# A change to a kernel

A Trainium2 kernel in raw Bass. Each change is traced through the code before it is run; then its result is given, and at the end why.

## The inputs

From the reference program:

~~~python
D_MODEL = 1024
BATCH = 1
SEQ = 2048
DEPTH = 2
DEC_BATCH = 1
DEC_SEQ = 32
PAST_LEN = 2048
CHUNK = 64
Q_BLOCK = 128
HEAD_DIM = 64
D_MIX = D_MODEL
A_WIDTH = D_MIX // 2
A_HEADS = A_WIDTH // HEAD_DIM
A_KV_HEADS = A_HEADS // 4
A_GROUP = A_HEADS // A_KV_HEADS
IDX_HEADS = A_HEADS
IDX_DIM = HEAD_DIM
IDX_W_SCALE = (IDX_HEADS * IDX_DIM) ** -0.5
TOPK_MAX = 256
B_WIDTH = D_MIX // 4
B_HEADS = B_WIDTH // HEAD_DIM
C_WIDTH = D_MIX // 4
C_HEADS = C_WIDTH // HEAD_DIM
ROPE_THETA = 10000.0
EPS = 1e-6
_SIZES = (A_WIDTH, A_KV_HEADS * HEAD_DIM, A_KV_HEADS * HEAD_DIM, A_WIDTH,
          IDX_HEADS * IDX_DIM, IDX_DIM, IDX_HEADS,
          B_WIDTH, B_WIDTH, B_WIDTH, B_WIDTH,
          C_WIDTH, C_WIDTH, C_WIDTH, C_WIDTH)
SPLIT_IDX = tuple(int(s) for s in np.cumsum(_SIZES)[:-1])
N_IN = int(sum(_SIZES))
kernel_name = 'hymba_dsa_hgrn2_retention_stream_step'
_drawn_inputs = setup_inputs
def setup_inputs(seed: int = 0) -> dict:
    key = jax.random.key(seed)
    ks = jax.random.split(key, 16)
    nrm = jax.random.normal
    f32 = jnp.float32
    return {
        'x_prompt': nrm(ks[0], (BATCH, SEQ, D_MODEL), f32),
        'x_sample': nrm(ks[1], (DEC_BATCH, DEC_SEQ, D_MODEL), f32),
        'cache_k': nrm(ks[2], (DEPTH, DEC_BATCH, PAST_LEN, A_KV_HEADS, HEAD_DIM), f32),
        'cache_v': nrm(ks[3], (DEPTH, DEC_BATCH, PAST_LEN, A_KV_HEADS, HEAD_DIM), f32),
        'cache_idx_k': nrm(ks[4], (DEPTH, DEC_BATCH, PAST_LEN, IDX_DIM), f32),
        'state_hgrn': 0.5 * nrm(ks[5], (DEPTH, DEC_BATCH, B_HEADS, HEAD_DIM, HEAD_DIM), f32),
        'state_ret': 4.0 * nrm(ks[6], (DEPTH, DEC_BATCH, C_HEADS, HEAD_DIM, HEAD_DIM), f32),
        'norm_g': 1.0 + 0.02 * nrm(ks[7], (DEPTH, D_MODEL), f32),
        'w_in': nrm(ks[8], (DEPTH, D_MODEL, N_IN), f32) * (D_MODEL ** -0.5),
        'q_norm_g': 1.0 + 0.02 * nrm(ks[9], (DEPTH, HEAD_DIM), f32),
        'k_norm_g': 1.0 + 0.02 * nrm(ks[10], (DEPTH, HEAD_DIM), f32),
        'hgrn_lb_logits': 0.5 * nrm(ks[11], (DEPTH, B_WIDTH), f32),
        'hgrn_norm_g': 1.0 + 0.02 * nrm(ks[12], (DEPTH, HEAD_DIM), f32),
        'ret_norm_g': 1.0 + 0.02 * nrm(ks[13], (DEPTH, HEAD_DIM), f32),
        'w_out': nrm(ks[14], (DEPTH, D_MIX, D_MODEL), f32) * (D_MIX ** -0.5),
    }
def setup_inputs(seed=0):
    import zlib
    import numpy as np
    out = dict(_drawn_inputs(seed))
    spreads = {}
    factors = {'q_norm_g': 27.395, 'hgrn_norm_g': 7.044, 'ret_norm_g': 6.365}
    for name, (base, spread) in spreads.items():
        noise = np.random.default_rng([zlib.crc32(name.encode()), seed]).standard_normal(out[name].shape)
        drawn = base * np.exp(spread * noise) if base else spread * noise
        out[name] = __import__('jax').numpy.asarray(drawn.astype(out[name].dtype))
    for name, factor in factors.items():
        out[name] = (out[name] * factor).astype(out[name].dtype)
    return out
~~~

## The kernel

This version passes the check below. Parts that the changes do not touch are left out, as marked.

~~~python
from contextlib import ExitStack
import numpy as np
import concourse.bass as bass
from concourse import mybir
F32 = mybir.dt.float32
BF16 = mybir.dt.bfloat16
F16 = mybir.dt.float16
I32 = mybir.dt.int32
ALU = mybir.AluOpType
ACT = mybir.ActivationFunctionType
AX_X = mybir.AxisListType.X
P = 128
HD = 64
HALF = HD // 2
CHUNK = 64
A_HEADS, KV_HEADS = 8, 2
GRP = A_HEADS // KV_HEADS
EPS = 1e-6
IDX_W_SCALE = (A_HEADS * HD) ** -0.5
WIN = 32
NIT = 24
ACT_COUNTS = 0.45
BIG = 1e30
W_SCALE = 1024.0
# ... lines 25 to 31 stand in the diff
GOFF = {n: sum(w for _, w in GROUPS[:i]) for i, (n, _) in enumerate(GROUPS)}
N_IN = sum(w for _, w in GROUPS)
NG = len(GROUPS)
PJ_BANKS = 4
AX_BANKS = 3
CHAINS = 2
PIECE = 512
ACT_G = {"bqf": 1, "big": 2, "cvg": 3, "aq": 4, "ag": 5}
DVE_G = {"big": 1, "cqk": 2, "cvg": 3, "iq": 4, "kvi": 5, "aq": 6, "ag": 7}
DVE_STEPS = 49
class Steps:
    def __init__(self, eng, sem, base=0):
        self.eng, self.sem, self.base, self.n = eng, sem, base, 0
    def __call__(self, ins):
        self.n += 1
        ins.then_inc(self.sem, 1)
        self.eng.wait_ge(self.sem, self.base + self.n)
def build(nc, xin, cache_k, cache_v, cache_i, st_h, st_r, norm_g, w_in, q_g, k_g, lb_logits, h_g, r_g, w_out,
          c_rope, c_ident, c_causal, c_dmat, c_lrow, c_ksc, c_gt, c_bmask, c_pow,
          xs, k_p, v_p, ik_p, hg_p, rt_p, k_s, v_s, ik_s, hg_s, rt_s):
    DEPTH, D = w_in.shape[0], w_out.shape[3]
    DC = D // P
    SEQ = k_p.shape[1]
    TS = k_s.shape[1]
    PAST = cache_k.shape[2]
    NB = SEQ // P
    NPB = PAST // P
    K_P, K_S = min(256, SEQ // 4), min(256, (PAST + TS) // 4)
    NBLK = NB + 1
    def scratch(name, shape, dt=F32):
        return nc.dram_tensor(name, shape, dt, kind="Internal").ap()
    k16_d = scratch("k16_d", [2, P, SEQ + TS], F16)
    ik16_d = scratch("ik16_d", [2, P, SEQ + TS], F16)
    q16_d, iq16_d = scratch("q16_d", [NBLK, P, 8 * P], F16), scratch("iq16_d", [NBLK, P, 8 * P], F16)
    iw_d, y_d = scratch("iw_d", [NBLK, P, 8]), scratch("y_d", [NBLK, P, D])
    def rows(b):
        return (b * P, P) if b < NB else (SEQ, TS)
    def rows_in(l, r0, T):
        return xs[l, r0:r0 + T, :] if l else xin[r0:r0 + T, :]
    def recurrent_half(l, sem):
        with ExitStack() as ctx:
            def sb(name, shape, dt=F32):
                return ctx.enter_context(nc.sbuf_tensor(f"{name}_{l}", shape, dt))
            wh, wl = sb("w_in_hi", [P, DC * N_IN], F16), sb("w_in_lo", [P, DC * N_IN], F16)
# ... lines 76 to 83 left out
            ng = sb("ng", [P, DC])
# ... lines 85 to 88 left out
            hTh, hTl = sb("hTh", [P, 2, DC, P], F16), sb("hTl", [P, 2, DC, P], F16)
# ... lines 90 to 127 left out
            trh = [t[:].bitcast(F16).rearrange("p (c t) -> p c t", c=DC) for t in TR]
            attv = ATT[:].rearrange("p (c t) -> p c t", c=4)
            consts, states_in, x_in = sem("consts"), sem("states_in"), sem("x_in")
            w_stage_in = [sem(f"w_stage_in{i}") for i in range((W_STAGES + len(SPARE) * DC) // 2)]
            w_hi_ok, w_lo_ok = sem("w_hi_ok"), [sem(f"w_lo_ok{g}") for g in range(NG)]
            chunks = [(g, c) for g in range(NG) for c in range(DC)]
            prep, gains, w_scaled = sem("prep"), sem("gains"), sem("w_scaled")
            x_sq, x_ms, x_rs, xh_ok, xl_ok, xT_ok, hTh_ok, hTl_ok = (sem(n) for n in (
                "x_sq", "x_ms", "x_rs", "xh_ok", "xl_ok", "xT_ok", "hTh_ok", "hTl_ok"))
            proj, act_read, dve_read = sem("proj"), sem("act_read"), sem("dve_read")
            bqfT_ok, bq_copied, ef_ok, f_ok, lf_ok, b_ok, eb_ok, kt_ok, hq_ok = (sem(n) for n in (
                "bqfT_ok", "bq_copied", "ef_ok", "f_ok", "lf_ok", "b_ok", "eb_ok", "kt_ok", "hq_ok"))
            k2t_ok, k2_ok, atth_ok, atth_m = (sem(n) for n in ("k2t_ok", "k2_ok", "atth_ok", "atth_m"))
            rpc_ok, cqkT_ok, cqkT_c, cqs_ok, attr_ok, attr_m = (sem(n) for n in (
                "rpc_ok", "cqkT_ok", "cqkT_c", "cqs_ok", "attr_ok", "attr_m"))
            oh_ok, or_ok, sqo_ok, msoh, rsoh, sh_ok, yb_ok = (sem(n) for n in (
                "oh_ok", "or_ok", "sqo_ok", "msoh", "rsoh", "sh_ok", "yb_ok"))
            rpi_ok, iqT_ok, iqh_ok, iql_ok = sem("rpi_ok"), sem("iqT_ok"), sem("iqh_ok"), sem("iql_ok")
            sqk_ok, msk, rsk_ok, ki_ok, kh_ok, kl_ok, kiT_ok, kiT_c, av_ok = (sem(n) for n in (
                "sqk_ok", "msk", "rsk_ok", "ki_ok", "kh_ok", "kl_ok", "kiT_ok", "kiT_c", "av_ok"))
            sqa_ok, msa, rsa_ok, aq_ok, aqT_ok, qh_ok, ql_ok = (sem(n) for n in (
                "sqa_ok", "msa", "rsa_ok", "aq_ok", "aqT_ok", "qh_ok", "ql_ok"))
            dve_step, even_heads = sem("dve_step"), sem("even_heads")
            st_q, st_iq, st_ki, st_k, st_v, st_y, st_st = (sem(n) for n in (
                "st_q", "st_iq", "st_ki", "st_k", "st_v", "st_y", "st_st"))
            own = list(range(W_STAGES))
            six, seven = (list(range(W_STAGES + DC * i, W_STAGES + DC * i + DC)) for i in range(2))
            stage_of = six + seven + own + six[:4] + six[4:] + seven[:4] + seven[4:] + own + seven[:4] + seven[4:] + own + seven[:4] + own + own
            def weights(g, c, half):
                n0, wd = DC * GOFF[GROUPS[g][0]] + c * GROUPS[g][1], GROUPS[g][1]
                return half[:, n0:n0 + wd]
            def stage(i):
                u, wd = stage_of[i], GROUPS[chunks[i][0]][1]
                if u < W_STAGES:
                    return wst[:, u, 0:wd]
                g, k = SPARE[(u - W_STAGES) // DC], (u - W_STAGES) % DC
                n0 = (DC * GOFF[GROUPS[g][0]]) // 2 + 512 * (k % (DC // 2))
                half = wh if k < DC // 2 else wl
                return half[:].bitcast(F32)[:, n0:n0 + wd]
            def arrived(i):
                return w_stage_in[stage_of[i] // 2], 16 * sum(stage_of[j] // 2 == stage_of[i] // 2 for j in range((i | 1) + 1))
            def last_in(u, i):
                return max((j for j in range(i) if stage_of[j] == u), default=None)
            def staged_over(g):
# ... lines 172 to 178 stand in the diff
            def wait(eng, s, value):
                if isinstance(value, int) and value <= 0:
                    return
                eng.wait_ge(s, value)
            block = ctx.enter_context(nc.Block())
            @block.sync
            def _(sp):
                def load_x(b):
                    r0, T = rows(b)
                    sp.dma_start(x[0:T, :], rows_in(l, r0, T)).then_inc(x_in, 16)
                def store_pairs(dst, b, T, hi, lo, done):
                    for half, src in enumerate((hi, lo)):
                        for kv in range(2):
                            sp.dma_start(dst[b, half * HD:(half + 1) * HD, kv * 4 * T:(kv + 1) * 4 * T],
                                         src[kv * HD:(kv + 1) * HD, :, 0:T]).then_inc(done, 16)
                load_x(0)
                sp.dma_start(ng[:], norm_g[l, :, :]).then_inc(gains, 16)
                for i, (g, c) in enumerate(chunks):
                    if i == DC:
                        for d, s in ((rope[:], c_rope[:, :, :]), (causal[:], c_causal[:, :]), (dmat[:], c_dmat[:, :, :]),
                                     (lrow[:], c_lrow[:, :, :]), (ksc[:], c_ksc[:, :, :]), (gt[:], c_gt[:, :, :]),
                                     (bmask[:], c_bmask[:, :]), (qg[:], q_g[l, :, :]), (kg[:], k_g[l, :, :]),
                                     (hg[:], h_g[l, :, :]), (rg[:], r_g[l, :, :])):
                            sp.dma_start(d, s).then_inc(consts, 16)
                    before = last_in(stage_of[i], i)
                    if before is not None:
                        sp.wait_ge(*low_done(before))
                    sp.dma_start(stage(i), weights(g, c, w_in[l])).then_inc(arrived(i)[0], 16)
                for b in range(NBLK):
                    if b >= 1:
                        sp.wait_ge(ql_ok, b)
                        store_pairs(q16_d, b - 1, P, qh, ql, st_q)
                    r0, T = rows(b)
                    dst_k, dst_v, dst_i = (k_p, v_p, ik_p) if b < NB else (k_s, v_s, ik_s)
                    o0 = r0 if b < NB else 0
                    if b == NB:
                        sp.wait_ge(sh_ok, 2 * NB)
                        for j in range(4):
                            sp.dma_start(hg_p[l, j, :, :], head_square(S2, j)).then_inc(st_st, 16)
                            sp.dma_start(rt_p[l, j, :, :], head_square(R2, j)).then_inc(st_st, 16)
                        sp.wait_ge(st_st, 8 * 16)
# ... lines 220 to 257 left out
            def _(pe):
                mm = nc.tensor.matmul
                def transposes(dst, src, T):
                    for c, s in enumerate(src):
                        last = nc.tensor.transpose(dst[:, c, 0:T], s, ident[0:T, 0:T])
                    return last
                def x_transposes(t):
                    for bank, src in enumerate((xh, xl)):
                        pe.wait_ge(xh_ok if bank == 0 else xl_ok, t + 1)
                        wait(pe, kiT_c if bank == 0 else iql_ok, t)
                        for k in range(DC):
                            last = nc.tensor.transpose(trh[bank][:, k, :], src[:, k * P:(k + 1) * P], identh[:])
                        last.then_inc(xT_ok, 1)
                def project(t, T, par, n, c0=0, c1=DC):
# ... lines 272 to 282 left out
                    if isinstance(t, int) and t == 0:
                        pe.wait_ge(w_lo_ok[g], DC)
                    out = PJ[g % PJ_BANKS][0:T, 0:wd]
                    for c in range(c0, c1):
                        mm(out, hTh[:, par, c, 0:T], weights(g, c, wh), start=(c == 0), stop=False)
                        mm(out, hTh[:, par, c, 0:T], weights(g, c, wl), start=False, stop=False)
                        last = mm(out, hTl[:, par, c, 0:T], weights(g, c, wh), start=False, stop=(c == DC - 1))
                    if c1 == DC:
                        last.then_inc(proj, 1)
                def block_of(t, T, par):
# ... lines 293 to 342 left out
                    transposes(trv[1], [qrp[0:T, c * P:(c + 1) * P] for c in range(4)], T).then_inc(iqT_ok, 1)
                    pe.wait_ge(attr_m, t + 1)
                    pe.wait_ge(sh_ok, 2 * t + 1)
                    pe.wait_ge(yb_ok, 2 * t + 1)
                    recurrence(T, cqs, R2, attr, cv, cks, or_ok)
                    project(t, T, par, "ag", 0, 3)
                    pe.wait_ge(kl_ok, t + 1)
                    for c, s in enumerate((akh[:, 0:P], akh[:, P:2 * P], akl[:, 0:P], akl[:, P:2 * P])):
                        last = nc.tensor.transpose(trh[0][:, c, 0:T], s[0:T, :], identh[0:T, 0:T])
                    last.then_inc(kiT_ok, 1)
                    project(t, T, par, "ag", 3, 5)
                    if T == P:
                        x_transposes(t + 1)
                    project(t, T, par, "ag", 5, DC)
                def query_transposes(t, T):
                    pe.wait_ge(aq_ok, t + 1)
                    transposes(attv, [qrp[0:T, c * P:(c + 1) * P] for c in range(4)], T).then_inc(aqT_ok, 1)
                def recurrence(T, q, state, att, v, kend, done):
                    for p in range(2):
                        mm(OU[0:T, p * P:(p + 1) * P], q[:, p, 0:T], state[:, p, :], start=(p == 0), stop=False)
                    for h in range(4):
                        mm(OU[0:T, h * HD:(h + 1) * HD], att[0:T, h, 0:T], v[0:T, h * HD:(h + 1) * HD],
                           start=False, stop=(h == 3))
                    for p in range(2):
                        ke = kend[0:T, p, :] if len(kend.shape) == 3 else kend[0:T, p * P:(p + 1) * P]
                        last = mm(OU[:, 256 + p * P:256 + (p + 1) * P], ke, v[0:T, p * P:(p + 1) * P], start=True, stop=True)
                    last.then_inc(done, 1)
                pe.wait_ge(prep, 1)
                x_transposes(0)
                block_of(0, P, 0)
                if NB > 2:
                    with pe.Fori(1, NB - 1, 2) as t:
                        block_of(t, P, 1)
                        block_of(t + 1, P, 0)
                block_of(NB - 1, P, 1)
                block_of(NB, TS, 0)
                query_transposes(NB, TS)
            @block.scalar
            def _(act):
                A = nc.scalar.activation
                def split_weights(g0, g1):
# ... lines 384 to 391 stand in the diff
                    A(xh[:].bitcast(BF16), x[:], ACT.Square, accum_out=ssx[:]).then_inc(x_sq, 1)
                def x_high(t):
                    act.wait_ge(x_rs, t + 1)
                    A(xh[:], x[:], ACT.Copy, scale=rsx[:, 0:1]).then_inc(xh_ok, 1)
                def hT_high(t, par):
                    act.wait_ge(xT_ok, 2 * t + 1)
                    A(hTh[:, par], trh[0], ACT.Copy).then_inc(hTh_ok, 1)
                def read_proj(t, n):
                    act.wait_ge(proj, t * NG + GI[n] + 1)
                def block_of(t, T, par):
                    pj = {n: PJ[GI[n] % PJ_BANKS] for n in GI}
                    read_proj(t, "bqf")
                    wait(act, bqfT_ok, t)
                    A(bqf[0:T, :, :], pj["bqf"][0:T, :].rearrange("p (c n) -> p c n", c=4), ACT.Copy, scale=UNSCALE).then_inc(act_read, 1)
                    if isinstance(t, int) and t == 0:
                        split_weights(2, 3)
                    if not isinstance(t, int) or t > 0:
                        query_high(t - 1, P)
                    read_proj(t, "big")
                    wait(act, oh_ok, t)
                    A(bi[0:T, :], pj["big"][0:T, 0:256], ACT.Copy, scale=UNSCALE)
                    wait(act, yb_ok, 2 * t)
                    A(gb[0:T, :], pj["big"][0:T, 256:512], ACT.Tanh, scale=UNSCALE / 2).then_inc(act_read, 1)
                    act.wait_ge(bqfT_ok, t + 1)
                    A(ef[:, :, 0:T], trv[0][:, 2:4, 0:T], ACT.Exp, scale=-1.0).then_inc(ef_ok, 1)
                    A(bqT[:, :, 0:T], trv[0][:, 0:2, 0:T], ACT.Copy).then_inc(bq_copied, 1)
                    if isinstance(t, int) and t == 0:
                        split_weights(3, 4)
                    act.wait_ge(f_ok, t + 1)
                    A(fT[:, :, 0:T], fT[:, :, 0:T], ACT.Ln).then_inc(lf_ok, 1)
                    act.wait_ge(b_ok, t + 1)
                    wait(act, kt_ok, t)
                    wait(act, atth_ok, t)
                    A(qe[:, :, 0:T], bT[:, :, 0:T], ACT.Exp).then_inc(eb_ok, 1)
                    if T > WIN:
                        A(qw[:, :, WIN:T], qw[:, :, WIN:T], ACT.Exp).then_inc(eb_ok, 1)
                    else:
                        A(qw[:, :, 0:T], bT[:, :, 0:T], ACT.Exp).then_inc(eb_ok, 1)
                    for p in range(2):
                        A(k2T[:, p, 0:T], bT[:, p, 0:T], ACT.Exp, scale=-1.0, bias=bT[:, p, T - 1:T])
                        for i in range(T // WIN):
# ... lines 433 to 435 left out
                    if isinstance(t, int) and t == 0:
                        split_weights(4, 6)
# ... lines 438 to 447 left out
                    if isinstance(t, int) and t == 0:
                        split_weights(6, 8)
# ... lines 450 to 468 left out
                    A(iqh[:, :, 0:T], trv[1][:, :, 0:T], ACT.Copy).then_inc(iqh_ok, 1)
                    act.wait_ge(ki_ok, t + 1)
                    A(akh[0:T, :], aki[0:T, :], ACT.Copy).then_inc(kh_ok, 1)
                    act.wait_ge(or_ok, t + 1)
                    act.wait_ge(msoh, 2 * t + 1)
                    A(sqo[0:T, :], OU[0:T, 0:256], ACT.Square).then_inc(sqo_ok, 1)
                    act.wait_ge(kiT_ok, t + 1)
                    wait(act, st_ki, 64 * t)
                    A(kiT[:, :, 0:T], trh[0][:, 0:4, 0:T], ACT.Copy).then_inc(kiT_c, 1)
                    if T == P:
                        hT_high(t + 1, 1 - par)
                    read_proj(t, "ag")
                    wait(act, st_y, 48 * t)
                    A(ga[0:T, :], pj["ag"][0:T, :], ACT.Tanh, scale=UNSCALE / 2).then_inc(act_read, 1)
                def query_high(t, T):
                    act.wait_ge(aqT_ok, t + 1)
                    wait(act, st_q, 64 * t)
                    A(qh[:, :, 0:T], attv[:, :, 0:T], ACT.Copy).then_inc(qh_ok, 1)
                act.wait_ge(prep, 1)
                x_squares(0)
                x_high(0)
                split_weights(0, 1)
                hT_high(0, 0)
                split_weights(1, 2)
                block_of(0, P, 0)
                if NB > 2:
                    with act.Fori(1, NB - 1, 2) as t:
                        block_of(t, P, 1)
                        block_of(t + 1, P, 0)
                block_of(NB - 1, P, 1)
                block_of(NB, TS, 0)
                query_high(NB, TS)
            @block.gpsimd
            def _(pool):
                def rsqrt(src_ok, done, out, in_, value):
                    pool.wait_ge(src_ok, value)
                    nc.gpsimd.tensor_tensor(out, in_, mhalf[0:in_.shape[0], 0:in_.shape[1]], ALU.pow).then_inc(done, 1)
                def block_of(t, T):
                    if T == P:
                        rsqrt(x_ms, x_rs, rsx[:], ssx[:], t + 2)
                    rsqrt(msoh, rsoh, rso[0:T, 0, :], sso[0:T, 0, :], 2 * t + 1)
# ... lines 510 to 527 stand in the diff
                        block_of(t, P)
                block_of(NB, TS)
            @block.vector
            def _(dve):
                V = nc.vector
                def bc(ap, shape, axis):
                    return ap.unsqueeze(axis).broadcast_to(shape)
                def mean_square(step, ss, sq, n, done, width=HD):
                    step(V.tensor_reduce(ss, sq.rearrange("p (h d) -> p h d", h=n), AX_X, ALU.add))
                    V.tensor_scalar(ss, ss, 1.0 / width, EPS, ALU.mult, ALU.add).then_inc(done, 1)
                def rotate(step, t, T, src, dst, nh, read=(), done=()):
                    cos, sin = rope[0:T, t, 0:HALF], rope[0:T, t, HALF:HD]
                    s3 = src.rearrange("p (g d) -> p g d", d=HALF)
                    s4 = src.rearrange("p (h g d) -> p h g d", g=2, d=HALF)
                    d4 = dst.rearrange("p (h g d) -> p h g d", g=2, d=HALF)
                    a, b = rt1[0:T, 0:nh * HD], rt2[0:T, 0:nh * HD]
                    a3 = a.rearrange("p (g d) -> p g d", d=HALF)
                    a4 = a.rearrange("p (h g d) -> p h g d", g=2, d=HALF)
                    b4 = b.rearrange("p (h g d) -> p h g d", g=2, d=HALF)
                    step(V.tensor_tensor(a3, s3, bc(cos, [T, 2 * nh, HALF], 1), ALU.mult))
                    step(V.tensor_tensor(b4[:, :, 0, :], s4[:, :, 1, :], bc(sin, [T, nh, HALF], 1), ALU.mult))
                    step(V.tensor_tensor(b4[:, :, 1, :], s4[:, :, 0, :], bc(sin, [T, nh, HALF], 1), ALU.mult), *read)
                    step(V.tensor_tensor(d4[:, :, 0, :], a4[:, :, 0, :], b4[:, :, 0, :], ALU.subtract))
                    step(V.tensor_tensor(d4[:, :, 1, :], a4[:, :, 1, :], b4[:, :, 1, :], ALU.add), *done)
                def state_update(step, state, decay, done, value):
                    u = OU[:, 256:512].rearrange("p (c n) -> p c n", c=2)
                    ut3 = ut.rearrange("p (c n) -> p c n", c=2)
                    step(V.tensor_tensor(ut3, u, bc(bmask[:], [P, 2, P], 1), ALU.mult))
                    for p in range(2):
                        step(V.scalar_tensor_tensor(out=state[:, p, :], in0=state[:, p, :], scalar=decay[:, p:p + 1],
                                                    in1=ut3[:, p, :], op0=ALU.mult, op1=ALU.add),
                             *((done, value) if p == 1 else ()))
                def block_of(t, T, par):
                    base = t * DVE_STEPS if isinstance(t, int) else dve.snap(t * DVE_STEPS)
                    n = [0]
                    def step(ins, done=None, value=None):
                        if done is not None:
                            ins.then_inc(done, 1)
                            dve.wait_ge(done, value)
                            return
                        n[0] += 1
                        ins.then_inc(dve_step, 1)
                        dve.wait_ge(dve_step, base + n[0])
                    def was_read(group):
                        return dve_read, t * len(DVE_G) + DVE_G[group]
                    kind = 0 if T == P else 1
                    nw = T // WIN
                    pj = {g: PJ[GI[g] % PJ_BANKS] for g in GI}
                    def read_proj(g):
                        dve.wait_ge(proj, t * NG + GI[g] + 1)
                    def gate(out, x, group):
                        step(V.scalar_tensor_tensor(out=out, in0=out, scalar=1.0, in1=x, op0=ALU.add, op1=ALU.mult),
                             *was_read(group))
                    first = isinstance(t, int) and t == 0
                    if not isinstance(t, int) or t > 0:
                        query_low(t - 1, P)
                    dve.wait_ge(ef_ok, t + 1)
                    fv = fT[:, :, 0:T]
                    step(V.tensor_scalar(ef[:, :, 0:T], ef[:, :, 0:T], 1.0, None, ALU.add))
                    step(V.reciprocal(ef[:, :, 0:T], ef[:, :, 0:T]))
                    for p in range(2):
                        step(V.tensor_scalar(fT[:, p, 0:T], ef[:, p, 0:T], lbl[:, 1, p:p + 1], lbl[:, 0, p:p + 1],
# ... lines 590 to 595 stand in the diff
                    gb3, gc3 = (g[0:T, :].rearrange("p (h d) -> p h d", h=4) for g in (gb, gc))
                    step(V.tensor_tensor(gb3, gb3, bc(hg[0:T, :], h3, 1), ALU.mult))
                    dve.wait_ge(lf_ok, t + 1)
                    for p in range(2):
                        step(V.tensor_tensor_scan(bT[:, p, 0:T], ones[:, 0:T], fT[:, p, 0:T], 0.0, ALU.mult, ALU.add),
                             *((b_ok, t + 1) if nw == 1 and p == 1 else ()))
                    for p in range(2):
                        if nw > 1:
                            if p == 0:
                                wait(dve, atth_ok, t)
                            step(V.tensor_tensor(qw[:, p, WIN:T].rearrange("p (w s) -> p w s", s=WIN),
                                                 bT[:, p, WIN:T].rearrange("p (w s) -> p w s", s=WIN),
                                                 bT[:, p, WIN - 1:T - 1:WIN].unsqueeze(2).broadcast_to([P, nw - 1, WIN]),
                                                 ALU.subtract), *((b_ok, t + 1) if p == 1 else ()))
                    dve.wait_ge(eb_ok, 2 * t + 2)
                    step(V.tensor_tensor(qe[:, :, 0:T], qe[:, :, 0:T], bqT[:, :, 0:T], ALU.mult))
                    if nw > 1:
                        step(V.tensor_tensor(qw[:, :, WIN:T], qw[:, :, WIN:T], bqT[:, :, WIN:T], ALU.mult))
                    dve.wait_ge(kt_ok, t + 1)
                    for p in range(2):
# ... lines 616 to 621 stand in the diff
                    rotate(step, t, T, pj["cqk"][0:T, :], rpc[0:T, :], 8, was_read("cqk"))
                    step(V.tensor_tensor(cks[0:T, :].rearrange("p (h d) -> p h d", h=4),
                                         rpc[0:T, 256:512].rearrange("p (h d) -> p h d", h=4),
                                         ksc[0:T, kind, :].unsqueeze(2).broadcast_to(h3), ALU.mult), rpc_ok, t + 1)
                    dve.wait_ge(act_read, t * len(ACT_G) + ACT_G["cvg"])
                    gate(gc[0:T, :], pj["cvg"][0:T, 256:512], "cvg")
                    step(V.tensor_tensor(gc3, gc3, bc(rg[0:T, :], h3, 1), ALU.mult))
                    dve.wait_ge(cqkT_c, t + 1)
                    step(V.tensor_tensor(cqs[:, :, 0:T], trv[1][:, 0:2, 0:T], lrow[:, :, 0:T], ALU.mult), cqs_ok, t + 1)
                    dve.wait_ge(atth_ok, t + 1)
                    attp = ATT[:].rearrange("p (h t) -> p h t", h=4)
                    for i in range(nw):
                        m = (i + 1) * WIN
                        tw = slice(i * WIN, m)
                        step(V.tensor_tensor(atth[0:m, :, tw], attp[0:m, :, tw], bc(causal[0:m, tw], [m, 4, WIN], 1), ALU.mult),
                             *((atth_m, t + 1) if i == nw - 1 else ()))
                    if first:
                        split_weights(6, 8)
                    if T == P:
                        x_mean_square(t + 1)
                    read_proj("iq")
                    wait(dve, aqT_ok, t)
                    rotate(step, t, T, pj["iq"][0:T, :], qrp[0:T, :], 8, was_read("iq"), (rpi_ok, t + 1))
                    def mixer_out(j, state, decay, y, gate):
                        dve.wait_ge(sqo_ok, 2 * t + 1 + j)
                        mean_square(step, sso[0:T, j, :], sqo[0:T, :], 4, msoh)
                        state_update(step, state, decay, sh_ok, 2 * t + 1 + j)
                        dve.wait_ge(rsoh, 2 * t + 1 + j)
                        wait(dve, st_y, 48 * t)
                        y3 = y[0:T, :].rearrange("p (h d) -> p h d", h=4)
                        o3 = OU[0:T, 0:256].rearrange("p (h d) -> p h d", h=4)
                        step(V.tensor_tensor(y3, o3, rso[0:T, j, :].unsqueeze(2).broadcast_to(h3), ALU.mult))
                        step(V.tensor_tensor(y[0:T, :], y[0:T, :], gate[0:T, :], ALU.mult), yb_ok, 2 * t + 1 + j)
                    mixer_out(0, S2, elast, yb, gb)
                    dve.wait_ge(attr_ok, t + 1)
                    step(V.tensor_tensor(attr[0:T, :, 0:T], attp[0:T, :, 0:T], dmat[0:T, :, 0:T], ALU.mult), attr_m, t + 1)
                    kvi = pj["kvi"]
                    read_proj("kvi")
                    dve.wait_ge(sqk_ok, t + 1)
                    mean_square(step, ssk[0:T, :], sqk[0:T, :], 2, msk)
                    wait(dve, kiT_ok, t)
# ... lines 663 to 667 left out
                    step(V.tensor_tensor(k3, kvi[0:T, 0:P].rearrange("p (h d) -> p h d", h=2),
                                         rsk[0:T, :].unsqueeze(2).broadcast_to([T, 2, HD]), ALU.mult), *was_read("kvi"))
                    step(V.tensor_tensor(k3, k3, bc(kg[0:T, :], [T, 2, HD], 1), ALU.mult))
                    rotate(step, t, T, sqk[0:T, :], ak[0:T, :], 2, (), (ki_ok, t + 1))
                    dve.wait_ge(kh_ok, t + 1)
                    V.tensor_tensor(akl[0:T, :], aki[0:T, :], akh[0:T, :], ALU.subtract).then_inc(kl_ok, 1)
                    if T == P:
                        x_low(t + 1)
                    dve.wait_ge(act_read, t * len(ACT_G) + ACT_G["aq"])
                    mean_square(step, ssa[0:T, :], sqa[0:T, :], 8, msa)
                    dve.wait_ge(iqh_ok, t + 1)
                    V.tensor_tensor(iql[:, :, 0:T], trv[1][:, :, 0:T], iqh[:, :, 0:T], ALU.subtract).then_inc(iql_ok, 1)
                    dve.wait_ge(rsa_ok, t + 1)
                    a3 = sqa[0:T, :].rearrange("p (h d) -> p h d", h=8)
                    step(V.tensor_tensor(a3, pj["aq"][0:T, :].rearrange("p (h d) -> p h d", h=8),
                                         rsa[0:T, :].unsqueeze(2).broadcast_to([T, 8, HD]), ALU.mult), *was_read("aq"))
                    step(V.tensor_tensor(a3, a3, bc(qg[0:T, :], [T, 8, HD], 1), ALU.mult))
                    if T == P:
                        hT_low(t + 1, 1 - par)
                    dve.wait_ge(iqT_ok, t + 1)
                    rotate(step, t, T, sqa[0:T, :], qrp[0:T, :], 8, (), (aq_ok, t + 1))
                    dve.wait_ge(or_ok, t + 1)
                    mixer_out(1, R2, gt[:, kind, :], yc, gc)
                    read_proj("ag")
                    dve.wait_ge(act_read, t * len(ACT_G) + ACT_G["ag"])
                    gate(ga[0:T, :], pj["ag"][0:T, :], "ag")
                    if T == P:
                        assert n[0] == DVE_STEPS, n[0]
                def query_low(t, T):
                    dve.wait_ge(qh_ok, t + 1)
                    V.tensor_tensor(ql[:, :, 0:T], attv[:, :, 0:T], qh[:, :, 0:T], ALU.subtract).then_inc(ql_ok, 1)
                def x_mean_square(t):
                    dve.wait_ge(x_sq, t + 1)
                    V.tensor_scalar(ssx[:], ssx[:], 1.0 / D, EPS, ALU.mult, ALU.add).then_inc(x_ms, 1)
                def x_low(t):
                    dve.wait_ge(xh_ok, t + 1)
                    V.scalar_tensor_tensor(out=xl[:], in0=x[:], scalar=rsx[:, 0:1], in1=xh[:], op0=ALU.mult,
                                           op1=ALU.subtract).then_inc(xl_ok, 1)
                def hT_low(t, par):
                    dve.wait_ge(xT_ok, 2 * t + 2)
                    V.tensor_copy(hTl[:, par], trh[1]).then_inc(hTl_ok, 1)
# ... lines 709 to 714 stand in the diff
                V.memset(mhalf[:], -0.5)
                V.tensor_copy(identh[:], ident[:])
                dve.wait_ge(gains, 16)
                V.tensor_scalar(ng[:], ng[:], W_SCALE, None, ALU.mult).then_inc(prep, 1)
                dve.wait_ge(prep, 1)
                x_mean_square(0)
                V.memset(ones[:], 1.0)
                V.memset(S2[:], 0.0)
                V.memset(R2[:], 0.0)
                x_low(0)
                split_weights(0, 1)
                hT_low(0, 0)
                V.memset(kt[:], 0.0)
                V.memset(atth[:], 0.0)
                V.tensor_copy(lbl[:, 0, :], lbt[:, l, :])
                V.tensor_copy(lbl[:, 1, :], oml[:, l, :])
                dve.wait_ge(consts, 16 * 11)
                V.tensor_scalar(rope[:], rope[:], UNSCALE, None, ALU.mult)
                V.tensor_scalar(hg[:], hg[:], UNSCALE / 2, None, ALU.mult)
                V.tensor_scalar(rg[:], rg[:], UNSCALE / 2, None, ALU.mult).then_inc(prep, 1)
                dve.wait_ge(prep, 2)
                split_weights(1, 3)
                block_of(0, P, 0)
                if NB > 2:
                    with dve.Fori(1, NB - 1, 2) as t:
                        block_of(t, P, 1)
                        block_of(t + 1, P, 0)
                block_of(NB - 1, P, 1)
                block_of(NB, TS, 0)
                query_low(NB, TS)
    def attention_half(l, sem):
        with ExitStack() as ctx:
            def sb(name, shape, dt=F32):
                return ctx.enter_context(nc.sbuf_tensor(f"{name}_{l}", shape, dt))
            wo = [sb("w_out_hi", [P, DC, D], F16), sb("w_out_lo", [P, DC, D], F16)]
            LS = PAST + TS
            keys = [[[sb(f"key{n}{h}_{c}", [P, L], F16) for h in ("h", "l")] for n in range(3)]
                    for c, L in (("p", SEQ), ("s", LS))]
            va = [sb("va_p", [P, NB, 2, HD + 1]), sb("va_s", [P, NPB + 1, 2, HD + 1])]
            stg = [sb("stg0", [P, PIECE]), sb("stg1", [P, PIECE])]
            identb = sb("identb", [P, 4, P], BF16)
# ... lines 756 to 769 left out
            yTh, yTl = sb("yTh", [P, DC, P], F16), sb("yTl", [P, DC, P], F16)
# ... lines 771 to 810 left out
            def max_tiles(j):
                return [(h, i, c0, wd) for i, (c0, wd) in enumerate(tiles(keys_of(j)[1])) for h in range(8)]
# ... lines 813 to 822 left out
            items = [("w", n, h) for n in range(DC) for h in range(D // PIECE)]
# ... lines 824 to 838 left out
            def plan():
# ... lines 840 to 844 left out
                for u, (n, part) in enumerate(((2, 0), (0, 0), (1, 0), (2, 1), (0, 1), (1, 1))):
# ... lines 846 to 859 left out
                for j in range(NBLK):
# ... lines 861 to 869 left out
                    if searched(j):
# ... lines 871 to 873 left out
                        first = [("mask", searches[u - 3], 3)] if u >= 3 else []
                        for k, (h, c0, wd, _) in enumerate(idx_tiles(j)):
# ... lines 876 to 881 left out
                            job("DVE", "accumulate", j, k, 1.04 * wd + (240 if h else 70), wish + 0.03, ("relu", j, k), *first)
# ... lines 883 to 892 left out
                    for i, cost in enumerate(parts):
# ... lines 894 to 896 left out
                    for k, (h, i, c0, wd) in enumerate(max_tiles(j)):
# ... lines 898 to 911 left out
                    for i, (k0, kw, kv) in enumerate(steps(j)):
# ... lines 913 to 938 left out
                while True:
                    best = None
                    for e in heads:
                        pick = None
                        for kind, jobs in heads[e].items():
                            if at[e, kind] == len(jobs):
                                continue
# ... lines 946 to 966 left out
            ax_of = {use: u for u, use in enumerate(ax_uses)}
# ... lines 968 to 1050 left out
            def _(pe):
                mm = nc.tensor.matmul
                key_pairs_seen = []
                def key_pair(c, n, end):
                    for part in range(1 + (end > KEY_PARTS[0][1])):
                        if (c, n, part) in key_pairs_seen:
                            continue
# ... lines 1058 to 1155 left out
                def project(j, half):
# ... lines 1157 to 1164 left out
                    for c in range(DC):
                        mm(X[0:T, :], yTh[:, c, 0:T], wo[0][:, c, cols], start=(c == 0), stop=False)
                        mm(X[0:T, :], yTh[:, c, 0:T], wo[1][:, c, cols], start=False, stop=False)
                        last = mm(X[0:T, :], yTl[:, c, 0:T], wo[0][:, c, cols], start=False, stop=(c == DC - 1))
# ... lines 1169 to 1227 left out
            def _(pool):
# ... lines 1229 to 1236 left out
                def pair(n, _):
# ... lines 1238 to 1243 left out
                    G.tensor_tensor(lo, src[0:r], hi[0:r], ALU.subtract).then_inc(s["pair_ok"], 1)
# ... lines 1245 to 1251 left out
                def bisect(j, i):
# ... lines 1253 to 1261 left out
                    G.tensor_scalar(v["mid"], v["mid"], v["dlt"], stp[0:T, u % 3, i + 1:i + 2],
                                    ALU.add, ALU.subtract).then_inc(s[f"mid_ok{p}"], 1)
# ... lines 1264 to 1267 left out
            def _(dve):
                V = nc.vector
                step = Steps(dve, s["b_step"])
                def low_half(i, _):
                    dve.wait_ge(s["hi_ok"], i + 1)
                    src, hi, lo, scale = pair_of(i)
                    V.scalar_tensor_tensor(out=lo, in0=src, scalar=scale, in1=hi, op0=ALU.mult,
                                           op1=ALU.subtract).then_inc(s["lo_ok"], 1)
# ... lines 1276 to 1312 left out
                def y_low(j, half):
                    T = queries(j)
                    dve.wait_ge(s["yTh_ok"], 2 * j + half + 1)
                    V.tensor_tensor(yTl[:, 4 * half:4 * half + 4, 0:T], X[:].rearrange("p (c t) -> p c t", c=4)[:, :, 0:T],
                                    yTh[:, 4 * half:4 * half + 4, 0:T], ALU.subtract).then_inc(s["yTl_ok"], 1)
# ... lines 1318 to 1352 left out
                def mask(j, part):
# ... lines 1354 to 1366 left out
                    if part == 0:
                        dve.wait_ge(s[f"mid_ok{chain(j)}"], NIT * (turn(j) + 1))
                        step(V.tensor_tensor(v["lo"], v["mid"], last, ALU.subtract))
# ... lines 1370 to 1374 left out
                    elif part == 2:
                        step(V.tensor_tensor_scan(x, out, gt_hi, 0.0, ALU.add, ALU.subtract))
# ... lines 1377 to 1388 left out
    with ExitStack() as whole:
# ... lines 1390 to 1395 left out
        with ExitStack() as ctx:
# ... lines 1397 to 1409 left out
            def _(dve):
# ... lines 1411 to 1415 left out
                for l in range(DEPTH):
                    step(nc.vector.tensor_tensor(lg[:, l, :], lg[:, l, :], mx[:], ALU.subtract))
# ... lines 1418 to 1441 left out
def shape_constants(seq, past, ts):
# ... lines 1443 to 1457 left out
    for p in range(2):
        for j in range(2):
            r = slice(64 * j, 64 * j + 64)
            lrow[r, p, :] = np.exp((n + 1.0) * lg[2 * p + j])
            for v, T in enumerate((P, ts)):
                gt[r, v, p] = np.exp(T * lg[2 * p + j])
    for v, T in enumerate((P, ts)):
# ... lines 1465 to 1483 left out
def kernel(x_prompt, x_sample, cache_k, cache_v, cache_idx_k, state_hgrn, state_ret, norm_g, w_in, q_norm_g,
# ... lines 1485 to 1489 left out
    xp, xsm, ck, cv, ci, sh, sr, ng, wi, qg, kg, lb, hg, rg, wo = arr
    depth, d = ng.shape
# ... lines 1492 to 1496 left out
    ins = [np.concatenate([xp[0], xsm[0]], 0), ck.reshape(depth, past, 2 * HD).transpose(0, 2, 1),
           cv.reshape(depth, past // P, P, 2 * HD).transpose(0, 2, 1, 3), ci[:, 0].transpose(0, 2, 1), sh[:, 0], sr[:, 0],
           ng.reshape(depth, d // P, P).transpose(0, 2, 1),
# ... lines 1500 to 1507 left out
    for i, a in enumerate(ins):
# ... lines 1509 to 1511 left out
    for i, shape in enumerate(outs):
# ... lines 1513 to 1520 left out
~~~

## The check

Each version is built for the chip and then run in the instruction-level simulator with its race detector on. The run must end, and the outputs must be finite and agree with the reference within bounds. A version can fail by a data race, a semaphore race, a deadlock, NaN or inf, wrong values, a read of memory that it has not written, or a refusal by the build. The simulator fills memory that was never written with NaN and refuses most reads of bytes that still belong to an earlier tile.

## Change 1, to the kernel above

~~~diff
--- before.py
+++ after.py
@@ -25,7 +25,7 @@
 UNSCALE = 1.0 / W_SCALE
 W_STAGES = 4
 SPARE = (6, 7)
-POOL_LOW = (3, 4, 5)
+POOL_GROUPS, POOL_LOW = range(2, 7), (2, 5, 7)
 MASKED = 30000.0
 GROUPS = [("bqf", 512), ("big", 512), ("cqk", 512), ("cvg", 512), ("iq", 512), ("kvi", 328), ("aq", 512), ("ag", 512)]
 GI = {n: i for i, (n, _) in enumerate(GROUPS)}
@@ -172,7 +172,10 @@
                 units = range(W_STAGES + DC * SPARE.index(g), W_STAGES + DC * SPARE.index(g) + DC) if g in SPARE else ()
                 return [j for j in (last_in(u, DC * g) for u in units) if j is not None]
             def low_done(i):
-                return w_lo_ok[chunks[i][0]], chunks[i][1] + 1
+                g, c = chunks[i]
+                return w_lo_ok[g], DC if g in POOL_GROUPS else c + 1
+            def on_pool(i):
+                return chunks[i][0] in POOL_GROUPS and chunks[i][1] in POOL_LOW
             def head_square(state, j):
                 r = slice(HD * (j % 2), HD * (j % 2) + HD)
                 return state[r, j // 2, r]
@@ -384,8 +387,8 @@
                     for i in range(DC * g0, DC * g1):
                         g, c = chunks[i]
                         act.wait_ge(*arrived(i))
-                        for j in staged_over(g) if c == 0 else ():
-                            act.wait_ge(*low_done(j))
+                        for g2 in sorted({chunks[j][0] for j in staged_over(g)}) if c == 0 else ():
+                            act.wait_ge(w_lo_ok[g2], DC)
                         A(weights(g, c, wh), stage(i), ACT.Copy, scale=ng[:, c:c + 1]).then_inc(w_hi_ok, 1)
                 def x_squares(t):
                     act.wait_ge(x_in, 16 * t + 16)
@@ -510,18 +513,16 @@
                     rsqrt(msk, rsk_ok, rsk[0:T, :], ssk[0:T, :], t + 1)
                     rsqrt(msa, rsa_ok, rsa[0:T, :], ssa[0:T, :], t + 1)
                     rsqrt(msoh, rsoh, rso[0:T, 1, :], sso[0:T, 1, :], 2 * t + 2)
-                def split_low(g, n_scaled):
-                    for i in range(DC * g, DC * g + DC):
-                        c = chunks[i][1]
-                        pool.wait_ge(w_hi_ok, i + 1)
-                        nc.gpsimd.tensor_scalar(stage(i), stage(i), ng[:, c:c + 1], None, ALU.mult).then_inc(w_scaled, 1)
-                        n_scaled += 1
-                        pool.wait_ge(w_scaled, n_scaled)
-                        nc.gpsimd.tensor_tensor(weights(g, c, wl), stage(i), weights(g, c, wh), ALU.subtract).then_inc(w_lo_ok[g], 1)
+                def split_low(i, n):
+                    g, c = chunks[i]
+                    pool.wait_ge(w_hi_ok, i + 1)
+                    nc.gpsimd.tensor_scalar(stage(i), stage(i), ng[:, c:c + 1], None, ALU.mult).then_inc(w_scaled, 1)
+                    pool.wait_ge(w_scaled, n)
+                    nc.gpsimd.tensor_tensor(weights(g, c, wl), stage(i), weights(g, c, wh), ALU.subtract).then_inc(w_lo_ok[g], 1)
                 pool.wait_ge(prep, 1)
                 rsqrt(x_ms, x_rs, rsx[:], ssx[:], 1)
-                for k, g in enumerate(POOL_LOW):
-                    split_low(g, DC * k)
+                for n, i in enumerate(i for i in range(len(chunks)) if on_pool(i)):
+                    split_low(i, n + 1)
                 block_of(0, P)
                 if NB > 1:
                     with pool.Fori(1, NB) as t:
@@ -590,6 +591,8 @@
                                              ALU.mult, ALU.add))
                     dve.wait_ge(bq_copied, t + 1)
                     step(V.tensor_scalar(kkT[:, :, 0:T], fv, -1.0, 1.0, ALU.mult, ALU.add), f_ok, t + 1)
+                    if first:
+                        split_weights(3, 4)
                     dve.wait_ge(act_read, t * len(ACT_G) + ACT_G["big"])
                     gate(gb[0:T, :], pj["big"][0:T, 256:512], "big")
                     h3 = [T, 4, HD]
@@ -616,6 +619,8 @@
                         step(V.tensor_tensor(kt[:, p, 0:nw, 0:T], kt[:, p, 0:nw, 0:T],
                                              bc(kkT[:, p, 0:T], [P, nw, T], 1), ALU.mult))
                     step(V.tensor_tensor(k2T[:, :, 0:T], k2T[:, :, 0:T], kkT[:, :, 0:T], ALU.mult), hq_ok, t + 1)
+                    if first:
+                        split_weights(4, 6)
                     read_proj("cqk")
                     wait(dve, cqkT_ok, t)
                     wait(dve, or_ok, t)
@@ -709,6 +714,8 @@
                 def split_weights(g0, g1):
                     for i in range(DC * g0, DC * g1):
                         g, c = chunks[i]
+                        if on_pool(i):
+                            continue
                         dve.wait_ge(w_hi_ok, i + 1)
                         V.scalar_tensor_tensor(out=weights(g, c, wl), in0=stage(i), scalar=ng[:, c:c + 1],
                                                in1=weights(g, c, wh), op0=ALU.mult, op1=ALU.subtract).then_inc(w_lo_ok[g], 1)
~~~

### Trace

**Step 1. The hunks, in order.**
- Constants: `POOL_LOW` changes from groups (3,4,5) to chunk numbers (2,5,7), and `POOL_GROUPS = range(2, 7)` is new.
- `low_done(i)`: for groups 2..6 the wait on `w_lo_ok[g]` becomes `DC` = 8 instead of `c + 1`. `on_pool(i)` is new.
- ACT `split_weights`: the waits before group 6 or 7 become `w_lo_ok[g2]` >= 8 for each group that was last staged there.
- Pool: `split_low(i, n)` handles one chunk, and the outer loop takes every chunk with `on_pool(i)`. It touches `stage(i)`, `wl`, `w_scaled` and `w_lo_ok[g]`.
- DVE `block_of`: `split_weights(3, 4)` is added after `f_ok`, and `split_weights(4, 6)` after `hq_ok`, both only when `first`.
- DVE `split_weights`: skips chunks for which `on_pool(i)` holds.

**Step 2. Names and coverage.** Is each chunk's low half written exactly once? DVE calls cover (0,1), (1,3), (3,4), (4,6), (6,8), so all 64 chunks, minus the skipped ones. The Pool list is i = 18, 21, 23, 26, 29, 31, 34, 37, 39, 42, 45, 47, 50, 53, 55: 15 chunks, three for each of groups 2..6. Five DVE plus three Pool increments make 8 in those groups, and groups 0, 1, 7 get 8 from DVE alone. The two sets are disjoint because one predicate decides both. `first` is assigned before its new uses, and `on_pool` sits in the scope enclosing all engine functions.

**Step 3. Two producers on one semaphore.** Can a wait on `w_lo_ok[g]` be met by differing increments? For g in 2..6 the printed waits are `low_done` (8), the ACT wait (8) and the PE wait `pe.wait_ge(w_lo_ok[g], DC)` (8). The total is exactly 8, so each is met only by all of them. For groups 0, 1 and 7, `c + 1` remains, with DVE the only producer and its chunks taken in order; the Trainium skill's page on TensorE gives VectorE a strict FIFO queue. No ambiguous count is left.

**Step 4. Staging map.** `stage_of` gives: 0-7 six, 8-15 seven, 16-19 own, 20-23 six[:4], 24-27 six[4:], 28-31 seven[:4], 32-35 seven[4:], 36-39 own, 40-43 seven[:4], 44-47 seven[4:], 48-51 own, 52-55 seven[:4], 56-59 own, 60-63 own. That is 64 entries. The previous users that `low_done` waits on:
- 20-23 wait on 0-3, 24-27 on 4-7 (group 0).
- 28-31 wait on 8-11, 32-35 on 12-15 (group 1).
- 36-39 wait on 16-19, so all of group 2.
- 40-43 wait on 28-31, so all of group 3.
- 44-47 wait on 32-35, so all of group 4; 48-51 likewise.
- 52-55 wait on 40-43, so all of group 5.
- 56-59 wait on 48-51, so all of group 6.
- 60-63 wait on 56-59, group 7, `c + 1` = 1..4.

Does any DMA wait on a whole group that it belongs to? The only reuse inside one group is 60-63, and group 7 is outside `POOL_GROUPS`. Every other arrow points to a strictly earlier group, so SP has no cycle with itself.

**Step 5. Overwriting a stage in use.** Pool scales `stage(i)` in place. ACT has finished reading it (`w_hi_ok` >= i + 1), and DVE skips that chunk. Its second instruction follows `pool.wait_ge(w_scaled, n)`: the first call passes 1, the eighth 8, the last 15, each matching the increments made. The next DMA into a unit waits for 8 on the old group, which includes both engines' reads. `arrived(17)` asks for the same pair count as `arrived(16)`, and the next load of that pair, i = 36, comes behind all of group 2. Nothing overlaps.

**Step 6. Writing over the spare regions.** Group 6's region held units 4..11; their last users before i = 48 are 20-27, groups {2, 3}. ACT waits 8 on both before its first group 6 write. Group 7's region held units 12..19, last users 52-55 and 44-47, groups {6, 5}, again both at 8. Pool's writes to `weights(6, c, wl)` follow `w_hi_ok` >= 51, 54 and 56, hence follow ACT's waits. DVE's group 7 writes follow `w_hi_ok` >= 57. The collapsed set is stronger than the per-chunk waits it replaces.

**Step 7. Could DVE stop at the new `split_weights(3, 4)`?** It needs `w_hi_ok` 25, 26, 28, 29 and 31. ACT reaches its own (3, 4) after `ef_ok` and `bq_copied`, before its wait on `f_ok`, so it needs nothing beyond what DVE already issued. Loads 24-31 need the lows of 4-7 and 8-11, made by DVE before `block_of`. ACT then waits on `f_ok`, which is incremented before DVE's split. Both proceed.

**Step 8. And at `split_weights(4, 6)`?** Between the two splits DVE needs `act_read` for "big", `lf_ok`, `eb_ok` and `kt_ok`. ACT passes "big" and issues Ln after `f_ok`; the Exps follow `b_ok`. ACT's (4, 6) comes after the k2T and window work; lines 433-435 are left out. Loads 32-35 need group 1, 36-39 need group 2 (DVE's (1,3) plus Pool 18, 21, 23), 40-43 need group 3 (DVE's (3,4) plus Pool 26, 29, 31). For 44-47, group 4 must be complete: ACT makes highs 32-39 first, DVE takes its five inside this call, Pool takes 34, 37, 39. Pool waits only on highs. The chain moves.

**Step 9. PE's order, lines 293-342 left out.** Could PE need group 3 before the transposes that feed `ef_ok`? ACT's group 3 highs already came only after `bqfT_ok`, so the passing code could not have had that order. For groups 4 and 5, DVE needs no new PE product between its two splits. Group 6 lows were already at DVE's (6, 8), so that dependence is unchanged apart from Pool's share.

**Step 10. Pool now runs through i = 55 before `block_of(0, P)`.** Does someone need a Pool rsqrt first? DVE issues `x_mean_square(1)` after its (6, 8), and `msoh`, `msk`, `msa` later still. An `x_high(1)` on ACT ahead of ACT's (6, 8) would already have locked the passing version. In (6, 8), ACT makes highs 48-55, DVE and Pool finish group 6, SP then loads 56, and ACT goes on. Groups 4 and 5 completed earlier, so loads 48-55 are released.

**Step 11. Legality and counts.** Both low-half forms existed before with the same SBUF operands and dtypes, and no PSUM operand goes to Pool. `split_weights` does not call `step`, so the assertion on `DVE_STEPS` = 49 holds. Arithmetic per chunk is one of the two existing forms, so values stay within the same rounding. No tensor or semaphore is added.

**Step 12. Weighing.** No fault was found. The riskiest new access is the reload of a stage whose group is split between Pool and DVE; it is closed by `return w_lo_ok[g], DC if g in POOL_GROUPS else c + 1`. The remaining doubt is a lock through unseen ACT or PE lines, which the earlier placement of ACT's splits makes unlikely. The forecast is a pass.

Verdict before the run: it passes the check (chance of passing: 92 in 100).

### Result

The version passed the check. It also gave the right result on a Trainium2 chip.

## Why change 1 passed

A near version deadlocked:

~~~text
DeadlockException: Deadlock detected!
simulate(): machine quiescent with 42 timeline(s) still parked — deadlock:
  core 0 I-1001: parked on SemWait { wait: SyncWait { sync_type: semaphore, id: 165, ant_name: Some("rpi_ok"), wait_mode: sem_ge_imm, wait_value: Some(1), wait_reg: None }, receive_overhead_ns: 29 }
  core 0 I-217: parked on SemWait { wait: SyncWait { sync_type: semaphore, id: 124, ant_name: Some("w_lo_ok7"), wait_mode: sem_ge_imm, wait_value: Some(8), wait_reg: None }, receive_overhead_ns: 0 }
[cut]
~~~

From that version to this one:

~~~diff
--- before.py
+++ after.py
@@ -26,5 +26,5 @@
 W_STAGES = 4
 SPARE = (6, 7)
-POOL_FROM, POOL_LOW = 2, (2, 5, 7)
+POOL_GROUPS, POOL_LOW = range(2, 7), (2, 5, 7)
 MASKED = 30000.0
 GROUPS = [("bqf", 512), ("big", 512), ("cqk", 512), ("cvg", 512), ("iq", 512), ("kvi", 328), ("aq", 512), ("ag", 512)]
@@ -173,7 +173,8 @@
                 return [j for j in (last_in(u, DC * g) for u in units) if j is not None]
             def low_done(i):
-                return w_lo_ok[chunks[i][0]], DC
+                g, c = chunks[i]
+                return w_lo_ok[g], DC if g in POOL_GROUPS else c + 1
             def on_pool(i):
-                return chunks[i][0] >= POOL_FROM and chunks[i][1] in POOL_LOW
+                return chunks[i][0] in POOL_GROUPS and chunks[i][1] in POOL_LOW
             def head_square(state, j):
                 r = slice(HD * (j % 2), HD * (j % 2) + HD)
~~~

The weak point is the low-half semaphore when a stage is reused. From `return w_lo_ok[g], DC if g in POOL_GROUPS else c + 1`, a group whose low halves come from both the vector engine and Pool must be awaited at its total of 8. A smaller count would not say whose increments arrived.

Group 7 cannot be awaited that way. `stage_of` ends in `own + own`, so chunks 60-63 reuse the stages of 56-59, all in group 7. The near version's `return w_lo_ok[chunks[i][0]], DC` makes the load of chunk 60 wait for 8 increments. Only four chunks of group 7 have been loaded by then, so at most 4 can come.

Its message shows I-217 parked on `w_lo_ok7` at 8, likely this sync-engine wait. I-1001, parked on `rpi_ok` at 1, is likely the tensor engine: `rpi_ok` is incremented only after the vector engine's `split_weights(6, 8)`, which would be stuck for highs.

Here `range(2, 7)` leaves group 7 out. All its low halves then come from the vector engine in order, and chunks 60-63 wait for 1, 2, 3 and 4. All other reuse crosses to an earlier group, where 8 can be reached. The rule comes from the code: a wait before a load may not count work that needs that load. The message agrees.

The trace in hindsight. The forecast was right. Step 4 decided it: it found that "The only reuse inside one group is 60-63" and that group 7 keeps `c + 1`. Step 3 supplied the other half, a single ordered producer for group 7. Recounted: 64 stages, 15 Pool chunks, five plus three increments in groups 2 to 6, and the region users in step 6 all hold. Steps 8 and 9 rested partly on left-out scalar and tensor engine lines, and steps 9 and 10 argued partly from the passing version not locking. The simulator run settles the doubt about a lock there, and the chip run gave the right result.

To carry over. When a per-chunk wait before a staging load becomes a whole-group wait, check whether any stage is reused inside that same group. Where it is, keep one in-order producer for the group and a per-chunk count.
